# A change to a kernel

A Trainium2 kernel in raw Bass. Each change is traced through the code before it is run; then its result is given, and at the end why.

## The inputs

From the reference program:

~~~python
D_MODEL = 2048
BATCH = 1
SEQ = 256
DEPTH = 2
DEC_BATCH = 8
DEC_SEQ = 4
PAST_LEN = 1024
PAGE_SIZE = 128
D_A = D_MODEL // 2
A_GROUPS = 8
A_CHUNK = 128
B_HEADS = 8
B_HEAD_DIM = (D_MODEL // 2) // B_HEADS
D_B = B_HEADS * B_HEAD_DIM
MOBA_BLOCK = 256
MOBA_TOPK = 3
Q_BLOCK = 128
D_C = D_MODEL
CONV_W = 31
N_AB = (DEPTH + 1) // 2
N_CONV = DEPTH // 2
EPS = 1e-6
NEG = -1e30
kernel_name = 'hybrid_chunkmlp_moba_conformer_decode_step'
_drawn_inputs = setup_inputs
def setup_inputs(seed: int = 0) -> dict:
    key = jax.random.key(seed)
    ks = jax.random.split(key, 32)
    f = jnp.float32
    n_pages = PAST_LEN // PAGE_SIZE
    n_phys = (DEC_BATCH * n_pages * 5) // 4
    nrm = lambda k, s, sc: jax.random.normal(k, s, f) * sc
    d_ab_in = 3 * D_A + 4 * D_B
    perm = jax.random.permutation(ks[5], n_phys)[:DEC_BATCH * n_pages]
    return {
        'x_prompt': nrm(ks[0], (BATCH, SEQ, D_MODEL), 1.0),
        'x_sample': nrm(ks[1], (DEC_BATCH, DEC_SEQ, D_MODEL), 1.0),
        'cache_b_k': nrm(ks[2], (N_AB, n_phys, PAGE_SIZE, B_HEADS, B_HEAD_DIM), 1.0),
        'cache_b_v': nrm(ks[3], (N_AB, n_phys, PAGE_SIZE, B_HEADS, B_HEAD_DIM), 1.0),
        'state_c_conv': nrm(ks[4], (N_CONV, DEC_BATCH, CONV_W - 1, D_C), 0.5),
        'page_table': perm.reshape(DEC_BATCH, n_pages).astype(jnp.int32),
        'c_prompt': nrm(ks[6], (BATCH, D_MODEL), 1.0),
        'c_sample': nrm(ks[7], (DEC_BATCH, D_MODEL), 1.0),
        'ada_w': nrm(ks[8], (DEPTH, D_MODEL, 3 * D_MODEL), 0.5 * D_MODEL ** -0.5),
        'ada_b': nrm(ks[9], (DEPTH, 3 * D_MODEL), 0.01),
        'norm_g': 1.0 + nrm(ks[10], (DEPTH, D_MODEL), 0.05),
        'ab_w_in': nrm(ks[11], (N_AB, D_MODEL, d_ab_in), D_MODEL ** -0.5),
        'a_ln_g': 1.0 + nrm(ks[12], (N_AB, D_A), 0.05),
        'a_ln_b': nrm(ks[13], (N_AB, D_A), 0.05),
        'a_ws': nrm(ks[14], (N_AB, A_GROUPS, A_CHUNK, A_CHUNK), A_CHUNK ** -0.5),
        'a_bs': 1.0 + nrm(ks[15], (N_AB, A_GROUPS, A_CHUNK), 0.1),
        'ab_w_out': nrm(ks[16], (N_AB, D_A + D_B, D_MODEL), (D_A + D_B) ** -0.5),
        'c_w_in': nrm(ks[17], (N_CONV, D_MODEL, 3 * D_C), D_MODEL ** -0.5),
        'c_conv_w': nrm(ks[18], (N_CONV, CONV_W, D_C), CONV_W ** -0.5),
        'c_conv_b': nrm(ks[19], (N_CONV, D_C), 0.01),
        'c_ln_g': 1.0 + nrm(ks[20], (N_CONV, D_C), 0.05),
        'c_ln_b': nrm(ks[21], (N_CONV, D_C), 0.05),
        'c_w_out': nrm(ks[22], (N_CONV, D_C, D_MODEL), D_C ** -0.5),
        'final_norm_g': 1.0 + nrm(ks[23], (D_MODEL,), 0.05),
    }
def setup_inputs(seed=0):
    import zlib
    import numpy as np
    out = dict(_drawn_inputs(seed))
    spreads = {}
    factors = {'ada_b': 3.653, 'a_bs': 5.728, 'c_conv_b': 8.0, 'c_ln_g': 8.0, 'c_ln_b': 8.0}
    for name, (base, spread) in spreads.items():
        noise = np.random.default_rng([zlib.crc32(name.encode()), seed]).standard_normal(out[name].shape)
        drawn = base * np.exp(spread * noise) if base else spread * noise
        out[name] = __import__('jax').numpy.asarray(drawn.astype(out[name].dtype))
    for name, factor in factors.items():
        out[name] = (out[name] * factor).astype(out[name].dtype)
    return out
~~~

## The kernel

This version passes the check below. Parts that the changes do not touch are left out, as marked.

~~~python
from contextlib import ExitStack
import concourse.bass as bass
from concourse import mybir
F32 = mybir.dt.float32
F32R = mybir.dt.float32r
I32 = mybir.dt.int32
ACT = mybir.ActivationFunctionType
ALU = mybir.AluOpType
AX = mybir.AxisListType
P = 128
D = 2048
KC = D // P
SEQ = 256
NS, DS = 8, 4
SR0 = SEQ
R = SEQ + NS * DS
HEADS, HD = 8, 128
# ... lines 18 to 23 left out
CW = 31
HALO = CW - 1
NC9 = 1 + NS
EPS = 1e-6
NEG = -1e30
QSCALE = HD ** -0.5
SLOPES = [2.0 ** (-8.0 * (h + 1) / HEADS) for h in range(HEADS)]
PAIRS_QKV, PAIRS_REST, PAIRS_OUT, PAIRS_AB, PAIRS_Z = 12, 16, 8, 16, 8
P_AB = PAIRS_QKV + PAIRS_REST + PAIRS_OUT
# ... lines 33 to 39 stand in the diff
def trunk(nc, x_prompt, x_sample, cache_k, cache_v, state_conv, page_table, c_prompt, c_sample, ada_w, ada_b,
          norm_g, ab_w_in, a_ln_g, a_ln_b, a_ws, a_bs, ab_w_out, c_w_in, c_conv_w, c_conv_b, c_ln_g, c_ln_b,
          c_w_out, final_norm_g, y_prompt, y_sample, k_prompt, v_prompt, k_sample, v_sample, a_v_sample,
          conv_prompt, conv_sample):
    ada_v = ada_w.rearrange("l (k p) n -> l p k n", p=P)
    win_v = ab_w_in[0].rearrange("(k p) n -> p k n", p=P)
# ... lines 46 to 50 left out
    xp_v = x_prompt[0]
    xs_v = x_sample.rearrange("s i d -> (s i) d")
# ... lines 53 to 59 left out
    with ExitStack() as ctx:
        def sb(name, shape, dt=F32):
            return ctx.enter_context(nc.sbuf_tensor(name, shape, dt))
        def sem(name):
            return ctx.enter_context(nc.semaphore(name))
        XT = sb("XT", [P, KC, R])
        HH = sb("HH", [P, KC, R], F32R)
        HL = sb("HL", [P, KC, R], F32R)
        NACT = 56 * R
        ACTS = sb("ACTS", [P, NACT])
        WRAW = sb("WRAW", [P, 4, 4, 256])
        WHI = sb("WHI", [P, 4, 4, 256], F32R)
        WLO = sb("WLO", [P, 4, 4, 256], F32R)
        XR = sb("XR", [P, 4, 2048])
        CT = sb("CT", [P, KC, 32])
        ADA = sb("ADA", [P, 48, NC9])
        VT = sb("VT", [P, 208])
        IDENT = sb("IDENT", [P, P])
        ONES = sb("ONES", [P, P])
        SCR = sb("SCR", [P, 3 * R])
        CWT = sb("CWT", [P, KC, CW])
        RT = sb("RT", [P, 4])
        PS = ctx.enter_context(nc.psum_tensor("PS", [P, 8, 512], F32))
        ACC = [0, 1, 2, 3]
# ... lines 84 to 90 stand in the diff
        V_ALNG, V_ALNB = VT[:, 32:40], VT[:, 40:48]
        V_CB, V_CLNG, V_CLNB = VT[:, 48:64], VT[:, 64:80], VT[:, 80:96]
        V_FIN = VT[:, 96:112]
        V_ADAB = VT[:, 112:208]
        def A(lo, n, parts=P):
            return ACTS[0:parts, lo:lo + n]
        def chunks(first, n):
            return A(first * R, n * R).rearrange("p (c r) -> p c r", r=R)
        Q, K, V = chunks(0, 8), chunks(8, 8), chunks(16, 8)
        U, VA = chunks(32, 8), chunks(40, 8)
        KSM = A(15744, 160)
# ... lines 102 to 106 left out
        QROW, SLROW, SLOFF = KSM[:, 90:91], KSM[:, 91:92], KSM[:, 92:96]
        OMASK = KSM[:, 96:160].rearrange("p (b n) -> p b n", b=2)
# ... lines 109 to 117 stand in the diff
        ROWSEED = A(13824, P)
# ... lines 119 to 142 left out
        GP = SEQ + HALO + NS * EXPOS
        GLU = A(0, KC * GP).rearrange("p (c n) -> p c n", n=GP)
        Y = HF
        STROW = [GLU[0:120, :, HALO + P * t:HALO + P * t + P] for t in range(2)]
        EX = A(HOFF + KC * R, EXPOS * TAPROWS).rearrange("p (o l) -> p o l", l=TAPROWS)
# ... lines 148 to 154 stand in the diff
        s_setup_pe = sem("setup_transposed")
        s_setup_cp = sem("setup_copied")
        s_silu, s_crow = sem("cond_silu"), sem("cond_loaded")
# ... lines 158 to 164 left out
            "final_by_dve", "y_stored"))
# ... lines 166 to 175 stand in the diff
        s_act, s_dve, s_pool = sem("act_chain"), sem("dve_chain"), sem("pool_chain")
        s_stat, s_root = sem("statistic_ready"), sem("root_ready")
        s_rowt, s_rowc, s_rowc2 = sem("kv_rows_turned"), sem("kv_rows_copied"), sem("kv_rows_out")
        s_qs = sem("q_scaled")
# ... lines 180 to 203 left out
        xt_tr, xt_cp, acc_part = sem("x_turned"), sem("x_copied"), sem("partial_sums_taken")
        x_sq, x_diag, x_rb, s_sc = sem("x_row_squares"), sem("x_factors_spread"), sem("x_factors_summed"), sem("scale_ready")
        s_cw, s_cwt = sem("conv_weights_loaded"), sem("conv_weights_turned")
        s_xn = sem("x_times_factor")
# ... lines 208 to 215 left out
        def link(eng, who, ins):
            chain_n[who] += 1
            ins.then_inc(chain_sem[who], 1)
            eng.wait_ge(chain_sem[who], chain_n[who])
        def bc(ap, shape):
            return ap.to_broadcast(shape)
        def part(ap):
            return ap.rearrange("p c (s i) -> p c s i", i=DS)
        def store(eng, dst, src):
# ... lines 225 to 232 stand in the diff
                return win_v, 4 * (i % 4), 256 * col
# ... lines 234 to 243 stand in the diff
                act.wait_ge(w_used, i - 3)
            act.activation(WHI[:, i % 4], WRAW[:, i % 4], ACT.Copy).then_inc(w_hi, 1)
        def lo(eng, i):
            c = i % 4
            eng.wait_ge(w_hi, i + 1)
            eng.tensor_tensor(WLO[:, c], WRAW[:, c], WHI[:, c].bitcast(F32), ALU.subtract).then_inc(w_lo[c], 1)
        def product(pe, i, kk, n, k, banks, start, stop, read=None):
            c, out = i % 4, PS[:, banks[n], 0:R]
            whi, wlo = WHI[:, c, kk, n * P:(n + 1) * P], WLO[:, c, kk, n * P:(n + 1) * P]
            first = pe.matmul(out, whi, HH[:, k, :], start=start, stop=False)
            if read is not None:
                first.then_inc(read, 1)
            pe.matmul(out, whi, HL[:, k, :], start=False, stop=False)
            return pe.matmul(out, wlo, HH[:, k, :], start=False, stop=stop)
# ... lines 258 to 264 stand in the diff
                pe.wait_ge(w_lo[i % 4], i // 4 + 1)
            last = product(pe, i, kk, g % 2, 4 * c + kk, bank_pair(job), c == 0 and kk == 0, c == 3 and kk == 3, read)
            if g == 7:
                last.then_inc(w_used, 1)
        def rest_chunk(pe, n):
            for g in range(8):
                rest_part(pe, n, g)
# ... lines 272 to 278 stand in the diff
                pe.wait_ge(s_hl, KC + k + 1)
                for n in range(2):
                    last = product(pe, i, kk, n, k, bank_pair(q), h == 0 and kk == 0, h == 1 and kk == 3)
            last.then_inc(w_used, 1)
            if block is not None:
                ada_sum(pe, 16 + block, block, M1)
        def load_pair(sp, p, w_v, col):
            for c in range(4):
                sp.wait_ge(w_lo[c], p)
                sp.dma_start(WRAW[:, c], w_v[:, 4 * c:4 * c + 4, col:col + 256]).then_inc(w_raw[c], 16)
# ... lines 289 to 294 left out
        def products(pe, p, parity, inputs, turn=None):
            pe.wait_ge(acc_free, JO + p - 1)
            for c in range(4):
# ... lines 298 to 303 left out
                last.then_inc(w_used, 1)
                if c == 1 and turn is not None:
                    final_turn(pe, turn)
        def need(x, c):
            return 32 * min(x, 16) + 64 * max(0, min(x, 32) - 16) + 32 * max(0, x - 32)
# ... lines 309 to 315 stand in the diff
                             ada_v[layer, :, k:k + 2, col:col + 512]).then_inc(x_rdy[c], 16)
        def load_ada4(sp, x, a):
            for c in range(4):
                load_ada(sp, x, a, c)
        def ada_quarter(pe, x, a, bank, c):
            if a and c == 0:
                pe.wait_ge(ada_done, a)
            pe.wait_ge(x_rdy[c], need(x + 1, c))
            for kk in range(4):
                src = XR[:, c, kk * 512:(kk + 1) * 512].rearrange("p (m j b) -> p j m b", m=4, j=4)
                for j in range(4):
                    dst = PS[32 * j:32 * j + 32, bank, 0:P].rearrange("p (m b) -> p m b", m=4)
                    last = pe.matmul(dst, CT[:, 4 * c + kk, :], src[:, j],
                                     start=c == 0 and kk == 0, stop=c == 3 and kk == 3)
            last.then_inc(x_used[c], 1)
        def ada_sum(pe, x, a, bank, between=None):
            for c in range(4):
                ada_quarter(pe, x, a, bank, c)
# ... lines 334 to 376 stand in the diff
            link(dve, "dve", dve.tensor_tensor(sc, sc, bc(V_NORM[:, 16 * layer:16 * layer + 16].unsqueeze(2), [P, 16, NC9]), ALU.mult))
        def add_gated(dve, used, parity, n, seq):
            dve.wait_ge(w_used, used)
# ... lines 380 to 390 left out
            dve.tensor_tensor(xs, acc, xs, ALU.add).then_inc(s_res, 1)
            dve.wait_ge(s_res, seq + 1)
            dve.sem_inc(acc_free, 1)
        def root(act, n):
            act.wait_ge(s_stat, n)
            act.activation(RB, RB, ACT.Sqrt).then_inc(s_root, 1)
        def lo_part(dve, src, k, dst, count):
# ... lines 398 to 409 stand in the diff
                            (a_ln_b.rearrange("l (k p) -> (l k) p", p=P), 8),
                            (c_conv_b.rearrange("l (k p) -> (l k) p", p=P), 16),
# ... lines 412 to 441 stand in the diff
                pe.wait_ge(xt_cp, k - 3)
            for t, rows in ((0, P), (1, P), (2, NS * DS)):
# ... lines 444 to 522 stand in the diff
                link(dve, "dve", dve.tensor_scalar(OTMP[:, b, :], IOTA4, QROW, None, ALU.is_le))
            link(dve, "dve", dve.tensor_tensor(OTMP, OTMP, OMASK, ALU.mult))
            link(dve, "dve", dve.tensor_scalar(OTMP, OTMP, -NEG, NEG, ALU.mult, ALU.add))
            for n in range(NBLK):
                dve.tensor_scalar(SLOFF[:, n:n + 1], SLROW, float(BLOCK * n), None, ALU.mult)
# ... lines 528 to 551 stand in the diff
            pool.affine_select(out=IDENT[:], in_=IDENT[:], compare_op=ALU.not_equal, fill=1.0, base=0,
                               pattern=[[-1, P]], channel_multiplier=1).then_inc(s_ident, 1)
            pool.memset(ONES[:], 1.0).then_inc(s_ident, 1)
            pool.memset(RT[:, 3:4], EPS)
            pool.memset(RT[:, 0:3], 1.0).then_inc(s_ident, 1)
# ... lines 557 to 569 left out
                    last = pool.memset(OMASK[32 * j:32 * j + 32, b, DS * s:DS * s + DS], 1.0)
# ... lines 571 to 576 stand in the diff
                                         allow_small_or_imprecise_dtypes=True))
            pool.affine_select(out=PMASK[:, 0:P], in_=PMASK[:, 0:P], compare_op=ALU.is_ge, fill=-1e33, base=0,
                               pattern=[[-1, P]], channel_multiplier=1)
# ... lines 580 to 653 stand in the diff
# ... lines 654 to 656 left out
        def row_fill(pe, f):
            t, rt, half = FILLS[f]
            rows = P if rt < 2 else NS * DS
# ... lines 660 to 715 left out
        def prompt_out(pe, g):
# ... lines 717 to 724 left out
            pe.matmul(PS[:, M3, P:2 * P], v0, pt[:, P:2 * P], start=True, stop=False)
# ... lines 726 to 740 stand in the diff
            pe.wait_ge(ada_done, 12)
# ... lines 742 to 801 left out
        def prompt_take(dve, g):
            dve.wait_ge(s_po, g + 1)
            dve.tensor_copy(Q[:, g, 0:SEQ], PS[:, M3, 0:SEQ]).then_inc(s_pf, 1)
        def prompt_dve(dve):
            row_copy(dve, 7).then_inc(s_rowc2, 1)
# ... lines 807 to 816 stand in the diff
# ... lines 817 to 899 left out
        def k_pe(pe):
# ... lines 901 to 930 left out
# ... lines 931 to 937 stand in the diff
            act.wait_ge(zt_rdy, x + 1)
            act.sem_inc(acc_free, 1)
# ... lines 940 to 960 left out
        def row_exp(act, b):
            act.wait_ge(s_max, b + 1)
            act.activation(SROW, SROW, ACT.Exp, bias=NMAX, accum_out=ZSUM).then_inc(s_exp, 1)
        def k_act(act):
            act.wait_ge(s_kv, 16 * 5)
            act.wait_ge(s_po, HEADS)
            for u in range(8):
                for c in range(4):
                    k_save(act, u, c, 0)
                    if c % 2 == 0:
                        hi(act, 67 + 2 * u + c // 2)
# ... lines 972 to 978 stand in the diff
# ... lines 979 to 1163 left out
                    last.then_inc(g_vt, 1)
# ... lines 1165 to 1171 stand in the diff
            act.wait_ge(w_used, 109 + k // 4)
            act.wait_ge(zt_use, 5 + k // 2)
            act.activation(HH[:, k, :], VA[:, k, :], ACT.Copy).then_inc(s_hh, 1)
# ... lines 1175 to 1212 left out
        def mix_samples(dve):
# ... lines 1214 to 1216 left out
            for s in range(DS):
# ... lines 1218 to 1222 left out
                if s:
                    link(dve, "dve", dve.tensor_tensor(MIXS[:, :, :, s:], MIXS[:, :, :, s:], MIXT[:, :, :, s:], ALU.add))
# ... lines 1225 to 1231 stand in the diff
            va = VA[:, 2 * x:2 * x + 2, :]
# ... lines 1233 to 1433 left out
        def norm1_act(act):
# ... lines 1435 to 1446 left out
            act.wait_ge(w_used, 4 * P_AB)
            for k in range(KC):
                if k == 2:
                    state_copy(act, 5)
                if k == 4:
                    hi(act, 4 * P_AB + 2)
                    state_copy(act, 6)
                    state_copy(act, 7)
                if k == 8:
                    hi(act, 4 * P_AB + 3)
                act.wait_ge(s_hf, 4 + (k + 1 if k < 4 else k // 4 + 4))
                act.activation(HH[:, k, :], HF[:, k, :], ACT.Identity, bias=ADA[:, k, 0:1]).then_inc(s_hh, 1)
        def norm1_dve(dve):
            rb = PS[:, M2, 0:R]
            dve.wait_ge(s_root, 3)
            dve.reciprocal(rb, RB).then_inc(s_stat, 1)
            dve.wait_ge(s_stat, 3)
            def samples(q):
                hs = HF[:, 4 * q:4 * q + 4, SR0:R]
# ... lines 1466 to 1792 left out
        def out1_dve(dve):
# ... lines 1794 to 1817 left out
            dst, src, rows, rt = row_view(9)
            dve.tensor_scalar(dst, src, RT[:, 0:1], None, ALU.mult).then_inc(f_end0, 1)
            dve.tensor_scalar(YROW[2][:, 0:1536], YROW[2][:, 0:1536], RT[0:NS * DS, 2:3], None, ALU.mult)
            dst, src, rows, rt = row_view(11)
            dve.tensor_scalar(dst, src, RT[0:rows, 2:3], None, ALU.mult).then_inc(f_end0, 1)
        def out1_pool(pool):
# ... lines 1824 to 1827 left out
            for s in range(NS):
# ... lines 1829 to 1844 stand in the diff
# ... lines 1845 to 1976 left out
~~~

## The check

Each version is built for the chip and then run in the instruction-level simulator with its race detector on. The run must end, and the outputs must be finite and agree with the reference within bounds. A version can fail by a data race, a semaphore race, a deadlock, NaN or inf, wrong values, a read of memory that it has not written, or a refusal by the build. The simulator fills memory that was never written with NaN and refuses most reads of bytes that still belong to an earlier tile.

## Change 1, to the kernel above

~~~diff
--- before.py
+++ after.py
@@ -33,7 +33,9 @@
 P_Z = P_AB + PAIRS_AB
 P_OUT1 = P_Z + PAIRS_Z
 NQKV = 4 * PAIRS_QKV
-JO = NQKV + 16 + 16 - P_AB
+NPART = 2 * NQKV
+JO = NPART + 16 + 16 - P_AB
+QKV_ORDER = (4, 5, 6, 7, 0, 1, 2, 3, 8, 9, 10, 11)
 X_AB, A_AB = 36, 20
 TAPROWS = 72
 EXPOS = HALO + DS
@@ -84,7 +86,6 @@
         M0, M1, M2, M3 = 4, 5, 6, 7
         RB = SCR[:, 0:R]
         SQ = [SCR[:, R:2 * R], SCR[:, 2 * R:3 * R]]
-        ADAS = SCR[:, R:R + 512]
         ADAT = SCR[:, R:R + P]
         RZ = RT[:, 0:2]
         V_NORM = VT[:, 0:32]
@@ -109,9 +110,9 @@
         PST = A(15904, 16)
         PTAB = A(16064, 64, 1).bitcast(I32)
         XROW = [A(0, D), A(2048, D), A(4096, D, 32)]
-        CROW = A(6144, D, 32)
+        CONDS, CONDP = A(7424, P), A(7552, P, KC)
         VROWS1, VROWS2 = A(8192, P, 112), A(8320, P, 96)
-        CWROW = A(4608, CW * P, KC)
+        CWROW = A(6912, 512, 124).rearrange("p (t c) -> p t c", t=4)
         HOFF = KC * (SEQ + HALO + NS * EXPOS)
         HF = A(HOFF, KC * R).rearrange("p (c r) -> p c r", r=R)
         DIAG = A(13536, R)
@@ -148,7 +149,7 @@
         Z = XR[:].rearrange("p a n -> p (a n)")[:, 0:KC * R].rearrange("p (c r) -> p c r", r=R)
         YROW = [A(HOFF, D), A(HOFF + D, D), A(HOFF + 2 * D, D, 32)]
         s_rows = [sem(f"rows_loaded{t}") for t in range(3)]
-        s_cz = sem("crow_zeroed")
+        s_cz = sem("cond_zeroed")
         s_vec = sem("vectors_loaded")
         s_ptab = sem("page_table_loaded")
         s_ident = sem("identity_built")
@@ -166,10 +167,10 @@
         w_raw = [sem(f"w_raw{c}") for c in range(4)]
         w_lo = [sem(f"w_lo{c}") for c in range(4)]
         w_hi, w_used = sem("w_hi"), sem("w_used")
-        acc_free = sem("acc_free")
+        acc_free, s_half = sem("acc_free"), sem("half_chunk_done")
         x_rdy = [sem(f"x_rdy{c}") for c in range(4)]
         x_used = [sem(f"x_used{c}") for c in range(4)]
-        ada_cp, ada_tr, ada_part, ada_done = sem("ada_copied"), sem("ada_turned"), sem("ada_reduced"), sem("ada_done")
+        ada_tr, ada_done = sem("ada_turned"), sem("ada_done")
         s_sq, s_sqmm, va_sum = sem("squares_ready"), sem("squares_summed"), sem("va_chunks_added")
         s_pen = sem("penalty_added")
         s_hf, s_hh, s_hl = sem("rows_normalised"), sem("input_hi"), sem("input_lo")
@@ -225,8 +226,6 @@
             eng.dma_start(dst, src).then_inc(s_out, 16)
             OUTS[0] += 1
         def w_src(i):
-            if i < 48:
-                return win_v, 4 * (i // 12), 256 * (12 + i % 12)
             if i < 112:
                 r = (i - 48) // 4
                 col = (4 + r, 24 + r - 4, r - 8, 8 + r - 12)[r // 4]
@@ -234,10 +233,17 @@
             x, h = (i - 112) // 2 % 8, (i - 112) % 2
             return wout_v, 8 * ((i - 112) // 16) + 4 * h, 256 * x
         def w_load(sp, i):
-            c, (view, k, col) = i % 4, w_src(i)
+            c = i % 4
             if i >= 4:
                 sp.wait_ge(w_lo[c], i // 4)
-            sp.dma_start(WRAW[:, c], view[:, k:k + 4, col:col + 256]).then_inc(w_raw[c], 16)
+            if i < NQKV:
+                k, col = 2 * (i // 6), 256 * (12 + QKV_ORDER[2 * (i % 6)])
+                sp.dma_start(halves(WRAW, c), win_v[:, k:k + 2, col:col + 512]).then_inc(w_raw[c], 16)
+            else:
+                view, k, col = w_src(i)
+                sp.dma_start(WRAW[:, c], view[:, k:k + 4, col:col + 256]).then_inc(w_raw[c], 16)
+        def halves(w, c):
+            return w[:, c].rearrange("p k n -> p (k n)").rearrange("p (k n) -> p k n", k=2)
         def hi(act, i):
             act.wait_ge(w_raw[i % 4], 16 * (i // 4) + 16)
             if i >= 4:
@@ -258,7 +264,7 @@
         def bank_pair(job):
             return ACC[0:2] if job % 2 == 0 else ACC[2:4]
         def rest_part(pe, n, g, read=None):
-            i, job, c, kk = 48 + n, 48 + n // 4, n % 4, g // 2
+            i, job, c, kk = 48 + n, NPART + n // 4, n % 4, g // 2
             if g == 0:
                 if c == 0:
                     pe.wait_ge(acc_free, job - 1)
@@ -272,7 +278,7 @@
         def out_chunk(pe, y, block=None):
             i, q, h = 112 + y, y // 2, y % 2
             if h == 0:
-                pe.wait_ge(acc_free, 64 + q - 1)
+                pe.wait_ge(acc_free, NPART + 16 + q - 1)
             pe.wait_ge(w_lo[i % 4], i // 4 + 1)
             for kk in range(4):
                 k = 8 * (q // 8) + 4 * h + kk
@@ -309,7 +315,13 @@
         def load_ada(sp, x, a, c):
             if x:
                 sp.wait_ge(x_used[c], x)
-            layer, col = (0, 512 * (a // 2 + 4 * (a % 2))) if a < 8 else (0, 512 * a) if a < 12 else (1, 512 * (a - 12))
+            if a < 8:
+                for part_of in range(2):
+                    col = D * part_of + 256 * a
+                    sp.dma_start(XR[:, c, :].rearrange("p (k n) -> p k n", k=4)[:, :, 256 * part_of:256 * part_of + 256],
+                                 ada_v[0, :, 4 * c:4 * c + 4, col:col + 256]).then_inc(x_rdy[c], 16)
+                return
+            layer, col = (0, 512 * a) if a < 12 else (1, 512 * (a - 12))
             for half in range(2):
                 k = 4 * c + 2 * half
                 sp.dma_start(XR[:, c, half * 1024:(half + 1) * 1024].rearrange("p (k n) -> p k n", k=2),
@@ -334,43 +346,19 @@
                 if between is not None:
                     between(c)
         def ada_home(dve, x, a, bank):
-            b, layer = (a // 2 + 4 * (a % 2), 0) if a < 8 else (a, 0) if a < 12 else (a - 12, 1)
             dve.wait_ge(x_used[3], x + 1)
             dve.transpose(ADAT, PS[:, bank, 0:P]).then_inc(ada_tr, 1)
             dve.wait_ge(ada_tr, a + 1)
+            if a < 8:
+                dst, bias = (t.rearrange("p (t c) r -> p t c r", t=2)[:, :, 2 * a:2 * a + 2] for t in
+                             (ADA[:, 0:32, :], bc(V_ADAB[:, 0:32].unsqueeze(2), [P, 32, NC9])))
+                src = ADAT.rearrange("p (t c r) -> p t c r", t=2, c=2)[:, :, :, 0:NC9]
+                dve.tensor_tensor(dst, src, bias, ALU.add).then_inc(ada_done, 1)
+                return
+            b, layer = (a, 0) if a < 12 else (a - 12, 1)
             bias = V_ADAB[:, 48 * layer + 4 * b:48 * layer + 4 * b + 4]
             dve.tensor_tensor(ADA[:, 4 * b:4 * b + 4, :], ADAT.rearrange("p (m r) -> p m r", m=4)[:, :, 0:NC9],
                               bc(bias.unsqueeze(2), [P, 4, NC9]), ALU.add).then_inc(ada_done, 1)
-        def first_sum(pe, x, a, bank, between=None):
-            if a:
-                pe.wait_ge(ada_done, a)
-            for c in range(4):
-                pe.wait_ge(x_rdy[c], need(x + 1, c))
-                for kk in range(4):
-                    last = pe.matmul(PS[32 * kk:32 * kk + 32, bank, :], CT[:, 4 * c + kk, :],
-                                     XR[:, c, kk * 512:(kk + 1) * 512], start=c == 0, stop=c == 3)
-                last.then_inc(x_used[c], 1)
-                if between is not None:
-                    between(c)
-        def first_copy(act, x, a, bank):
-            act.wait_ge(x_used[3], x + 1)
-            if a:
-                act.wait_ge(ada_tr, a)
-            act.activation(ADAS, PS[:, bank, :], ACT.Copy).then_inc(ada_cp, 1)
-        def first_turn(pe, a):
-            pe.wait_ge(ada_cp, a + 1)
-            for m in range(4):
-                last = pe.transpose(PS[:, M1, m * P:(m + 1) * P], ADAS[:, m * P:(m + 1) * P], IDENT[:])
-            last.then_inc(ada_tr, 1)
-        def first_home(dve, a):
-            b = 4 * a
-            dve.wait_ge(ada_tr, a + 1)
-            dst = ADA[:, 4 * b:4 * b + 4, :]
-            src = PS[:, M1, :].rearrange("p (m j r) -> p m r j", m=4, j=4)[:, :, 0:NC9, :]
-            dve.tensor_reduce(dst, src, AX.X, ALU.add).then_inc(ada_part, 1)
-            dve.wait_ge(ada_part, a + 1)
-            bias = V_ADAB[:, 4 * b:4 * b + 4]
-            dve.tensor_tensor(dst, dst, bc(bias.unsqueeze(2), [P, 4, NC9]), ALU.add).then_inc(ada_done, 1)
         def scale_times_gain(dve, layer):
             sc = ADA[:, 16:32, :]
             link(dve, "dve", dve.tensor_scalar(sc, sc, 1.0, None, ALU.add))
@@ -398,12 +386,25 @@
             dve.wait_ge(s_hh, count + 1)
             dve.tensor_tensor(HL[:, dst, :], src[:, k, :], HH[:, dst, :].bitcast(F32), ALU.subtract).then_inc(s_hl, 1)
         def start_act(act):
-            act.wait_ge(s_cz, 1)
-            act.dma_start(CROW[0:1, :], c_prompt).then_inc(s_crow, 16)
-            act.dma_start(CROW[1:NC9, :], c_sample).then_inc(s_crow, 16)
-            act.dma_start(XROW[0], xp_v[0:P]).then_inc(s_rows[0], 16)
-            act.dma_start(XROW[1], xp_v[P:2 * P]).then_inc(s_rows[1], 16)
-            act.dma_start(XROW[2], xs_v).then_inc(s_rows[2], 16)
+            act.dma_start(CONDS, c_sample.rearrange("s (k p) -> (s k) p", p=P)).then_inc(s_crow, 16)
+            act.dma_start(CONDP, c_prompt.rearrange("s (k p) -> (s k) p", p=P)).then_inc(s_crow, 16)
+            act.wait_ge(s_ident, 2)
+            act.activation(SCR[:, 0:1], ONES[:, 0:1], ACT.Silu)
+            act.wait_ge(s_crow, 32)
+            act.activation(CONDS, CONDS, ACT.Silu)
+            act.activation(CONDP, CONDP, ACT.Silu).then_inc(s_silu, 1)
+            act.wait_ge(s_ident, 3)
+            for t, rows in ((0, P), (1, P), (2, NS * DS)):
+                act.wait_ge(s_rows[t], 16)
+                if t == 2:
+                    act.wait_ge(x_sq, 1)
+                act.activation(XSQ[t], XROW[t], ACT.Square, accum_out=RT[0:rows, t:t + 1]).then_inc(x_sq, 1)
+            hi(act, 0)
+            act.wait_ge(s_stat, 1)
+            act.activation(RT[:, 0:3], RT[:, 0:3], ACT.Sqrt).then_inc(s_root, 1)
+            modulate(act, 0)
+            hi(act, 1)
+        def small_loads(sp):
             at = 0
             for t, rows in ((norm_g.rearrange("l (k p) -> (l k) p", p=P), 32),
                             (a_ln_g.rearrange("l (k p) -> (l k) p", p=P), 8),
@@ -412,30 +413,12 @@
                             (c_ln_g.rearrange("l (k p) -> (l k) p", p=P), 16),
                             (c_ln_b.rearrange("l (k p) -> (l k) p", p=P), 16),
                             (final_norm_g.rearrange("(k p) -> k p", p=P), 16)):
-                act.dma_start(VROWS1[at:at + rows, :], t).then_inc(s_vec, 16)
+                sp.dma_start(VROWS1[at:at + rows, :], t).then_inc(s_vec, 16)
                 at += rows
-            act.dma_start(VROWS2, ada_b.rearrange("l (k p) -> (l k) p", p=P)).then_inc(s_vec, 16)
-            act.dma_start(PTAB, page_table.rearrange("(a s) t -> a (s t)", a=1)).then_inc(s_ptab, 16)
-            act.wait_ge(s_crow, 32)
-            act.activation(CROW, CROW, ACT.Silu).then_inc(s_silu, 1)
-            act.wait_ge(s_ident, 3)
-            for t, rows in ((0, P), (1, P), (2, NS * DS)):
-                act.wait_ge(s_rows[t], 16)
-                if t == 2:
-                    act.wait_ge(x_sq, 1)
-                act.activation(XSQ[t], XROW[t], ACT.Square, accum_out=RT[0:rows, t:t + 1]).then_inc(x_sq, 1)
-            act.wait_ge(s_stat, 1)
-            act.activation(RT[:, 0:3], RT[:, 0:3], ACT.Sqrt).then_inc(s_root, 1)
-            first_copy(act, 0, 0, M0)
-            hi(act, 0)
-            act.wait_ge(xt_tr, KC)
-            act.wait_ge(s_setup_pe, 2)
-            act.dma_start(CWROW.rearrange("k (w p) -> k w p", p=P),
-                          c_conv_w[0].rearrange("w (k p) -> k w p", p=P)).then_inc(s_cw, 16)
-            first_copy(act, 1, 1, M0)
-            modulate4(act, 0)
-            for i in range(1, 4):
-                hi(act, i)
+            sp.dma_start(VROWS2, ada_b.rearrange("l (k p) -> (l k) p", p=P)).then_inc(s_vec, 16)
+            sp.dma_start(CWROW, c_conv_w[0].rearrange("w (k p) -> (w k) p", p=P).rearrange("(t r) p -> r t p", t=4)
+                         ).then_inc(s_cw, 16)
+            sp.dma_start(PTAB, page_table.rearrange("(a s) t -> a (s t)", a=1)).then_inc(s_ptab, 16)
         XSQ = [A(HOFF, D), A(HOFF + D, D), A(HOFF, D, NS * DS)]
         def x_turn(pe, k):
             if k >= 4:
@@ -444,79 +427,90 @@
                 last = pe.transpose(PS[:, ACC[k % 4], t * P:t * P + rows], XROW[t][:, k * P:(k + 1) * P],
                                     IDENT[0:rows, 0:rows])
             last.then_inc(xt_tr, 1)
+        def keep_warm(pe, bank, count):
+            for _ in range(count):
+                pe.matmul(PS[:, bank, 0:P], ONES[:], ONES[:], start=True, stop=True)
         def start_pe(pe):
-            pe.wait_ge(s_ident, 3)
+            pe.wait_ge(s_ident, 2)
+            keep_warm(pe, M1, 12)
             pe.wait_ge(s_silu, 1)
-            for k in range(KC):
-                last = pe.transpose(PS[:, M3, k * 32:(k + 1) * 32], CROW[:, k * P:(k + 1) * P], IDENT[0:32, 0:32])
-            last.then_inc(s_setup_pe, 1)
+            pe.transpose(PS[:, M3, 0:P], CONDS, IDENT[:])
+            pe.transpose(PS[:, M3, P:P + KC], CONDP, IDENT[0:KC, 0:KC]).then_inc(s_setup_pe, 1)
+            keep_warm(pe, M1, 16)
+            for t in range(3):
+                pe.wait_ge(s_rows[t], 16)
+            for k in range(8):
+                x_turn(pe, k)
             pe.wait_ge(s_setup_cp, 1)
-            def between(c):
-                if c == 2:
-                    for t in range(3):
-                        pe.wait_ge(s_rows[t], 16)
-                    for k in range(4):
-                        x_turn(pe, k)
-            first_sum(pe, 0, 0, M0, between)
-            for k in range(4, 8):
+            ada_quarter(pe, 0, 0, M0, 0)
+            for k in range(8, 13):
+                x_turn(pe, k)
+            ada_quarter(pe, 0, 0, M0, 1)
+            for k in range(13, KC):
                 x_turn(pe, k)
             pe.wait_ge(s_vec, 8 * 16)
             pe.transpose(PS[:, M2, 0:112], VROWS1, IDENT[0:112, 0:112])
             pe.transpose(PS[:, M2, 112:208], VROWS2, IDENT[0:96, 0:96]).then_inc(s_setup_pe, 1)
-            for k in range(8, KC):
-                x_turn(pe, k)
-            first_turn(pe, 0)
             pe.wait_ge(s_consts, 1)
-            pe.wait_ge(s_setup_cp, 2)
-            pe.transpose(PS[:, M2, 0:P], ROWSEED, IDENT[:]).then_inc(s_setup_pe, 1)
+            pe.transpose(PS[:, M2, 256:384], ROWSEED, IDENT[:]).then_inc(s_setup_pe, 1)
             pe.wait_ge(x_diag, 1)
             for t, rows in ((0, P), (1, P), (2, NS * DS)):
                 last = pe.matmul(PS[:, M3, t * P:t * P + rows], ONES[0:rows, :], DIAG[0:rows, t * P:t * P + rows],
                                  start=True, stop=True)
             last.then_inc(x_rb, 1)
-            first_sum(pe, 1, 1, M0)
-            first_turn(pe, 1)
+            ada_quarter(pe, 0, 0, M0, 2)
+            pe.wait_ge(s_cw, 16)
+            for t in range(4):
+                last = pe.transpose(PS[:, M1, 124 * t:124 * t + 124], CWROW[:, t, :], IDENT[0:124, 0:124])
+            last.then_inc(s_cwt, 1)
+            ada_quarter(pe, 0, 0, M0, 3)
+            pe.wait_ge(xt_cp, KC)
+            keep_warm(pe, ACC[3], 24)
         def x_copy(dve, k):
             dve.wait_ge(xt_tr, k + 1)
             dve.tensor_copy(XT[:, k, :], PS[:, ACC[k % 4], 0:R]).then_inc(xt_cp, 1)
-        def x_scaled(dve, kg):
-            ks = slice(4 * kg, 4 * kg + 4)
-            dve.tensor_tensor(HF[:, ks, :], XT[:, ks, :], bc(RB.unsqueeze(1), [P, 4, R]), ALU.mult).then_inc(s_xn, 1)
+        def x_scaled(dve, k, n):
+            ks = slice(k, k + n)
+            dve.tensor_tensor(HF[:, ks, :], XT[:, ks, :], bc(RB.unsqueeze(1), [P, n, R]), ALU.mult).then_inc(s_xn, n)
         def start_dve(dve):
-            dve.memset(CROW, 0.0).then_inc(s_cz, 1)
+            dve.memset(CT[:], 0.0).then_inc(s_cz, 1)
             dve.wait_ge(s_setup_pe, 1)
-            dve.tensor_copy(CT[:], PS[:, M3, :].rearrange("p (k c) -> p k c", c=32)).then_inc(s_setup_cp, 1)
-            for k in range(8):
+            dve.wait_ge(s_cz, 1)
+            dve.tensor_copy(CT[:, :, 1:NC9], PS[:, M3, 0:P].rearrange("p (s k) -> p k s", k=KC))
+            dve.tensor_copy(CT[:, :, 0:1], PS[:, M3, P:P + KC].unsqueeze(2)).then_inc(s_setup_cp, 1)
+            for k in range(12):
                 x_copy(dve, k)
-            dve.wait_ge(s_setup_pe, 2)
-            dve.tensor_copy(VT[:], PS[:, M2, 0:208]).then_inc(s_setup_cp, 1)
             dve.wait_ge(x_sq, 3)
             link(dve, "dve", dve.tensor_scalar(RT[:, 0:3], RT[:, 0:3], 1.0 / D, EPS, ALU.mult, ALU.add))
             dve.reciprocal(RT[:, 0:3], RT[:, 0:3]).then_inc(s_stat, 1)
-            for k in range(8, KC):
+            for k in range(12, KC):
                 x_copy(dve, k)
             dve.wait_ge(s_root, 1)
             for t, rows in ((0, P), (1, P), (2, NS * DS)):
                 last = dve.tensor_scalar(DIAG[0:rows, t * P:t * P + rows], IDENT[0:rows, 0:rows], RT[0:rows, t:t + 1], None,
                                          ALU.mult)
             last.then_inc(x_diag, 1)
-            first_home(dve, 0)
             dve.wait_ge(s_setup_pe, 3)
-            dve.tensor_copy(QROW, PS[:, M2, 0:1])
-            link(dve, "dve", dve.tensor_copy(SLROW, PS[:, M2, 32:33]))
+            link(dve, "dve", dve.tensor_copy(VT[:], PS[:, M2, 0:208]))
+            sb1 = V_ADAB[:, 16:32]
+            dve.tensor_scalar(sb1, sb1, 1.0, None, ALU.add).then_inc(s_setup_cp, 1)
             dve.wait_ge(x_rb, 1)
             link(dve, "dve", dve.tensor_copy(RB, PS[:, M3, 0:R]))
             dve.wait_ge(xt_cp, KC)
-            x_scaled(dve, 0)
-            first_home(dve, 1)
-            scale4(dve, 0)
-            for k in range(4):
+            x_scaled(dve, 0, 2)
+            dve.tensor_copy(QROW, PS[:, M2, 256:257])
+            link(dve, "dve", dve.tensor_copy(SLROW, PS[:, M2, 288:289]))
+            dve.wait_ge(s_cwt, 1)
+            dve.tensor_copy(CWT[:], PS[:, M1, 0:KC * CW].rearrange("p (w k) -> p k w", k=KC)).then_inc(s_setup_cp, 1)
+            dve.wait_ge(s_setup_cp, 3)
+            ada_home(dve, 0, 0, M0)
+            scale(dve, 0)
+            lows(dve, 0)
+            lo(dve, 1)
+            x_scaled(dve, 2, 2)
+        def lows(dve, a):
+            for k in (2 * a, 2 * a + 1):
                 lo_part(dve, HF, k, k, k)
-            for i in range(1, 4):
-                lo(dve, i)
-            for kg in range(1, 4):
-                x_scaled(dve, kg)
-            own_mask(dve)
         def own_mask(dve):
             dve.wait_ge(s_consts, 2)
             for b in range(2):
@@ -528,24 +522,23 @@
             for b in range(2):
                 last = dve.scalar_tensor_tensor(OMASK[:, b, :], IOTA4, SLROW, OTMP[:, b, :], ALU.mult, ALU.add)
             last.then_inc(s_setup_cp, 1)
-        def scale4(dve, kg):
-            ks = slice(4 * kg, 4 * kg + 4)
-            sc = ADA[:, 16 + 4 * kg:20 + 4 * kg, :]
-            dve.wait_ge(ada_done, 2 * kg + 2)
-            link(dve, "dve", dve.tensor_scalar(sc, sc, 1.0, None, ALU.add))
-            dve.tensor_tensor(sc, sc, bc(V_NORM[:, ks].unsqueeze(2), [P, 4, NC9]), ALU.mult).then_inc(s_sc, 1)
-            dve.wait_ge(s_sc, kg + 1)
-            dve.wait_ge(s_xn, kg + 1)
+        def scale(dve, a):
+            ks = slice(2 * a, 2 * a + 2)
+            sc = ADA[:, 16 + 2 * a:18 + 2 * a, :]
+            dve.wait_ge(ada_done, a + 1)
+            dve.tensor_tensor(sc, sc, bc(V_NORM[:, ks].unsqueeze(2), [P, 2, NC9]), ALU.mult).then_inc(s_sc, 1)
+            dve.wait_ge(s_sc, a + 1)
+            dve.wait_ge(s_xn, 2 * a + 2)
             hs = part(HF[:, ks, SR0:R])
-            link(dve, "dve", dve.tensor_tensor(hs, hs, bc(sc[:, :, 1:NC9].unsqueeze(3), [P, 4, NS, DS]), ALU.mult))
-            dve.tensor_tensor(hs, hs, bc(ADA[:, ks, 1:NC9].unsqueeze(3), [P, 4, NS, DS]), ALU.add).then_inc(s_hf, 1)
-        def modulate4(act, kg):
-            act.wait_ge(s_sc, kg + 1)
-            act.wait_ge(s_xn, kg + 1)
-            for k in range(4 * kg, 4 * kg + 4):
+            link(dve, "dve", dve.tensor_tensor(hs, hs, bc(sc[:, :, 1:NC9].unsqueeze(3), [P, 2, NS, DS]), ALU.mult))
+            dve.tensor_tensor(hs, hs, bc(ADA[:, ks, 1:NC9].unsqueeze(3), [P, 2, NS, DS]), ALU.add).then_inc(s_hf, 1)
+        def modulate(act, a):
+            act.wait_ge(s_sc, a + 1)
+            act.wait_ge(s_xn, 2 * a + 2)
+            for k in (2 * a, 2 * a + 1):
                 link(act, "act", act.activation(HF[:, k, 0:SEQ], HF[:, k, 0:SEQ], ACT.Identity,
                                                 bias=ADA[:, k, 0:1], scale=ADA[:, 16 + k, 0:1]))
-                act.wait_ge(s_hf, kg + 1)
+                act.wait_ge(s_hf, a + 1)
                 act.activation(HH[:, k, :], HF[:, k, :], ACT.Copy).then_inc(s_hh, 1)
         def start_pool(pool):
             link(pool, "pool", pool.memset(IDENT[:], 0.0))
@@ -571,6 +564,8 @@
             link(pool, "pool", last)
             pool.sem_inc(s_consts, 1)
             lo(pool, 0)
+            for i in range(6, NQKV):
+                lo(pool, i)
             pool.wait_ge(s_hl, KC)
             pool.iota(PMASK[:, 0:P], [[1, P]], base=0, channel_multiplier=-1, allow_small_or_imprecise_dtypes=True)
             link(pool, "pool", pool.iota(PMASK[:, P:384], [[1, 2 * P]], base=-P, channel_multiplier=-1,
@@ -580,74 +575,89 @@
             pool.affine_select(out=PMASK[:, P:384], in_=PMASK[:, P:384], compare_op=ALU.is_ge, fill=-1e33, base=P,
                                pattern=[[-1, 2 * P]], channel_multiplier=1).then_inc(s_pm, 1)
         PART_SETS = [ACC[0:2], ACC[2:4], [M2, M3]]
-        SUM_AT = {3: 2, 8: 3, 13: 4, 19: 5, 25: 6, 31: 7, 37: 8, 41: 9, 45: 10}
-        def part_set(i):
-            return PART_SETS[i % 3 if i < NQKV - PAIRS_QKV else i % 2]
+        SUM_AT = {4: 1, 9: 2, 14: 3, 19: 4, 24: 5, 29: 6, 34: 7, 38: 8, 42: 9, 46: 10}
+        SINGLE = NPART - PAIRS_QKV
+        def part_set(q):
+            return PART_SETS[q % 3 if q < SINGLE else q % 2]
         def part_products(pe, i):
-            kg, j = i // PAIRS_QKV, i % PAIRS_QKV
-            if i >= 3:
-                pe.wait_ge(acc_free, i - 2 if i < NQKV - PAIRS_QKV + 2 else i - 1)
-            pe.wait_ge(w_lo[i % 4], i // 4 + 1)
-            for kk in range(4):
-                if j == 0:
-                    pe.wait_ge(s_hl, 4 * kg + kk + 1)
-                for n in range(2):
-                    last = product(pe, i, kk, n, 4 * kg + kk, part_set(i), kk == 0, kk == 3)
-            last.then_inc(w_used, 1)
+            g, c = i // 6, i % 4
+            whi, wlo = halves(WHI, c), halves(WLO, c)
+            pe.wait_ge(w_lo[c], i // 4 + 1)
+            for pair in range(2):
+                q = 2 * i + pair
+                if q >= 3:
+                    pe.wait_ge(acc_free, q - 2 if q < SINGLE + 2 else q - 1)
+                for kk in range(2):
+                    k = 2 * g + kk
+                    if i % 6 == 0:
+                        pe.wait_ge(s_hl, k + 1)
+                    for n in range(2):
+                        out = PS[:, part_set(q)[n], 0:R]
+                        at = slice((2 * pair + n) * P, (2 * pair + n + 1) * P)
+                        pe.matmul(out, whi[:, kk, at], HH[:, k, :], start=kk == 0, stop=False)
+                        pe.matmul(out, whi[:, kk, at], HL[:, k, :], start=False, stop=False)
+                        last = pe.matmul(out, wlo[:, kk, at], HH[:, k, :], start=False, stop=kk == 1)
+                last.then_inc((s_half, w_used)[pair], 1)
             if i in SUM_AT:
                 ada_sum(pe, SUM_AT[i], SUM_AT[i], M0)
-        def part_out(dve, i):
-            kg, j = i // PAIRS_QKV, i % PAIRS_QKV
-            dve.wait_ge(w_used, i + 1)
-            dst = A(2 * j * R, 2 * R).rearrange("p (c r) -> p c r", r=R)
-            src = PS[:, part_set(i)[0]:part_set(i)[0] + 2, 0:R]
-            if kg == 0:
-                dve.tensor_copy(dst, src).then_inc(acc_free, 1)
-            else:
-                if j < 2:
-                    dve.wait_ge(acc_free, PAIRS_QKV * kg)
-                dve.tensor_tensor(dst, src, dst, ALU.add).then_inc(acc_free, 1)
+        def part_view(q):
+            j = QKV_ORDER[q % PAIRS_QKV]
+            return (A(2 * j * R, 2 * R).rearrange("p (c r) -> p c r", r=R),
+                    PS[:, part_set(q)[0]:part_set(q)[0] + 2, 0:R])
+        def part_first(act, q):
+            act.wait_ge((s_half, w_used)[q % 2], q // 2 + 1)
+            dst, src = part_view(q)
+            act.activation(dst, src, ACT.Copy).then_inc(acc_free, 1)
+        def part_add(dve, q):
+            dve.wait_ge((s_half, w_used)[q % 2], q // 2 + 1)
+            if q % PAIRS_QKV == 0:
+                dve.wait_ge(acc_free, q)
+            dst, src = part_view(q)
+            dve.tensor_tensor(dst, src, dst, ALU.add).then_inc(acc_free, 1)
         def qkv_pe(pe):
             for i in range(NQKV):
                 part_products(pe, i)
-                if i == 4:
-                    pe.wait_ge(s_cw, 16)
-                    pe.wait_ge(acc_free, 3)
-                    for w in range(CW):
-                        last = pe.transpose(PS[:, M3, w * KC:(w + 1) * KC], CWROW[:, w * P:(w + 1) * P], IDENT[0:KC, 0:KC])
-                    last.then_inc(s_cwt, 1)
-                    pe.wait_ge(s_setup_cp, 4)
                 if i >= 45:
-                    pe.wait_ge(acc_free, 44)
+                    pe.wait_ge(acc_free, SINGLE + 4)
                     row_fill(pe, 2 * (i - 45))
                     row_fill(pe, 2 * (i - 45) + 1)
         def qkv_act(act):
             for i in range(NQKV):
-                hi(act, i + 4)
-                if i in (8, 20, 32):
-                    modulate4(act, i // PAIRS_QKV + 1)
+                if i < 6:
+                    part_first(act, 2 * i)
+                    hi(act, i + 2)
+                    part_first(act, 2 * i + 1)
+                if i >= 5:
+                    for n in {5: (8,), 6: (9, 10), 7: (11,)}.get(i, (i + 4,)):
+                        hi(act, n)
+                if i in SUM_AT and SUM_AT[i] < 8:
+                    modulate(act, SUM_AT[i])
                 if i >= 45:
                     row_copy(act, 2 * (i - 45)).then_inc(s_rowc, 1)
         def qkv_dve(dve):
             for i in range(NQKV):
-                kg, j = i // PAIRS_QKV, i % PAIRS_QKV
-                part_out(dve, i)
-                lo(dve, i + 4)
-                if i == 3:
-                    dve.wait_ge(s_cwt, 1)
-                    dve.tensor_copy(CWT[:], PS[:, M3, 0:KC * CW].rearrange("p (w k) -> p k w", k=KC)).then_inc(s_setup_cp, 1)
-                if i == 8 or i - 1 in SUM_AT and i != 9:
-                    a = SUM_AT[i if i == 8 else i - 1]
+                if i < 4:
+                    lo(dve, i + 2)
+                    if i < 3:
+                        x_scaled(dve, 4 * i + 4, 4)
+                    else:
+                        own_mask(dve)
+                if i >= 6:
+                    part_add(dve, 2 * i)
+                    part_add(dve, 2 * i + 1)
+                if i >= 44:
+                    lo(dve, i + 4)
+                if i in SUM_AT:
+                    a = SUM_AT[i]
                     ada_home(dve, a, a, M0)
-                    if i in (8, 20, 32):
-                        scale4(dve, kg + 1)
-                if kg < 3 and 9 <= j <= 10:
-                    for k in (4 * kg + 2 * j - 14, 4 * kg + 2 * j - 13):
-                        lo_part(dve, HF, k, k, k)
-                if 40 <= i < 44:
-                    q = Q[:, 2 * (i - 40):2 * (i - 40) + 2, :]
-                    dve.wait_ge(acc_free, i - 3)
-                    dve.tensor_scalar(q, q, QSCALE, None, ALU.mult).then_inc(s_qs, 1)
+                    if a < 8:
+                        scale(dve, a)
+                        lows(dve, a)
+                if i == 46:
+                    dve.wait_ge(acc_free, SINGLE + 8)
+                    for j in range(4):
+                        q = Q[:, 2 * j:2 * j + 2, :]
+                        dve.tensor_scalar(q, q, QSCALE, None, ALU.mult).then_inc(s_qs, 1)
                 if i >= 45:
                     row_copy(dve, 2 * (i - 45) + 1).then_inc(s_rowc2, 1)
         FILLS = [(K, 2, 0), (K, 2, 1), (K, 0, 0), (K, 0, 1), (K, 1, 0), (K, 1, 1),
@@ -726,15 +736,15 @@
             pe.matmul(PS[:, M3, P:2 * P], v1, pt[:, 2 * P:384], start=False, stop=True).then_inc(s_po, 1)
         def prompt_pe(pe):
             rest_chunk(pe, 0)
-            pe.wait_ge(acc_free, 46)
+            pe.wait_ge(acc_free, NPART - 2)
             row_fill(pe, 6)
             row_fill(pe, 7)
             rest_chunk(pe, 1)
             row_fill(pe, 8)
-            pe.wait_ge(acc_free, 48)
+            pe.wait_ge(acc_free, NPART)
             row_fill(pe, 9)
+            rest_chunk(pe, 2)
             ada_sum(pe, 11, 11, M1)
-            rest_chunk(pe, 2)
             row_fill(pe, 10)
             row_fill(pe, 11)
             rest_chunk(pe, 3)
@@ -807,10 +817,10 @@
             lo(dve, 52)
             row_copy(dve, 9).then_inc(s_rowc2, 1)
             lo(dve, 53)
-            ada_home(dve, 11, 11, M1)
             row_copy(dve, 11).then_inc(s_rowc2, 1)
             link(dve, "dve", dve.memset(QM, 0.0))
             mask_q(dve, 1)
+            ada_home(dve, 11, 11, M1)
             lo(dve, 54)
             va_out(dve, 0)
             dve.wait_ge(s_pm, 1)
@@ -931,7 +941,7 @@
             k_scores(pe, 7, 3)
         def silu_zt(act, job, x):
             act.wait_ge(w_used, 48 + 4 * (job - 47))
-            act.wait_ge(acc_free, job)
+            act.wait_ge(acc_free, NQKV + job)
             if x:
                 act.wait_ge(zt_use, x)
             act.activation(ZT, PS[:, bank_pair(job)[0]:bank_pair(job)[0] + 2, 0:R], ACT.Silu).then_inc(zt_rdy, 1)
@@ -972,7 +982,7 @@
                     k_save(act, u, c, 2)
                     if u < 2 and c % 2:
                         x = 2 * u + c // 2
-                        act.wait_ge(acc_free, 49 + x)
+                        act.wait_ge(acc_free, NPART + 1 + x)
                         act.activation(VA[:, 2 * x:2 * x + 2, :], VA[:, 2 * x:2 * x + 2, :], ACT.Gelu_apprx_tanh).then_inc(g_act, 1)
                     if u in (2, 4, 6) and c == 0:
                         silu_zt(act, 51 + u // 2, u // 2 - 1)
@@ -1165,7 +1175,7 @@
         def gelu_u(act, x):
             job = 56 + x
             act.wait_ge(w_used, 48 + 4 * (job - 47))
-            act.wait_ge(acc_free, job)
+            act.wait_ge(acc_free, NQKV + job)
             act.activation(U[:, 2 * x:2 * x + 2, :], PS[:, bank_pair(job)[0]:bank_pair(job)[0] + 2, 0:R],
                            ACT.Gelu_apprx_tanh).then_inc(acc_free, 1)
         def ya_hi(act, k):
@@ -1225,7 +1235,7 @@
             link(dve, "dve", dve.tensor_tensor(vs, MIXS, bc(BSB[:, :, 0:DS].unsqueeze(2), [P, GC, NS, DS]), ALU.add))
         def times_u(dve, x):
             va = VA[:, 2 * x:2 * x + 2, :]
-            dve.wait_ge(acc_free, 57 + x)
+            dve.wait_ge(acc_free, NPART + 9 + x)
             dve.wait_ge(g_mr, 4)
             link(dve, "dve", dve.tensor_tensor(va, va, U[:, 2 * x:2 * x + 2, :], ALU.mult))
         def times_za(dve, x):
@@ -1829,16 +1839,25 @@
                 store(pool, conv_sample[0, s, HALO - DS:HALO, :], CPROW[HALO + DS * s:HALO + DS * s + DS])
         @block.sync
         def _(sp):
+            sp.dma_start(XROW[0], xp_v[0:P]).then_inc(s_rows[0], 16)
+            sp.dma_start(XROW[1], xp_v[P:2 * P]).then_inc(s_rows[1], 16)
+            sp.dma_start(XROW[2], xs_v).then_inc(s_rows[2], 16)
+            small_loads(sp)
+            w_load(sp, 0)
             load_ada4(sp, 0, 0)
-            w_load(sp, 0)
-            load_ada4(sp, 1, 1)
-            i = 1
-            for a, upto in ((2, 5), (3, 11), (4, 16), (5, 21), (6, 27), (7, 33), (8, 39), (9, 45), (10, 49), (11, 53),
+            w_load(sp, 1)
+            w_load(sp, 2)
+            i = 3
+            for a, upto in ((1, 3), (2, 9), (3, 14), (4, 19), (5, 24), (6, 29), (7, 34), (8, 39), (9, 43), (10, 47), (11, 51),
                             (12, 57), (13, 60), (14, 63), (15, 66)):
                 while i < upto:
                     w_load(sp, i)
                     i += 1
-                load_ada4(sp, a, a)
+                for c in range(4):
+                    load_ada(sp, a, a, c)
+                    if a < 11 and c < 3:
+                        w_load(sp, i)
+                        i += 1
             for i in range(66, 69):
                 w_load(sp, i)
             sp.wait_ge(s_ptab, 16)
~~~

### Trace

1. The diff in its order.
   - Constants: `NPART = 96`, `JO = 128 - 36 = 92`, `QKV_ORDER` puts K first.
   - `ADAS` goes. `CROW` becomes `CONDS`/`CONDP`, `CWROW` moves to 6912, and `s_half` is added while `ada_cp` and `ada_part` go.
   - `w_load` fetches 2 k-chunks by 512 columns for i<48. `rest_part`, `out_chunk` and later waits are shifted by 48.
   - `load_ada`/`ada_home`: blocks a<8 carry 256 shift and 256 scale columns. The `first_*` helpers go.
   - `start_*`: vectors load on SP, `keep_warm` is added, transposes are reordered, CWT moves from bank M3 to M1.
   - `scale`/`modulate` work on two chunks. Pool takes `lo` 6..47. Parts become 96 half jobs with ACT copying q<12.
   - `prompt_*`: sum and home 11 move. SP interleaves weight and ADA loads.

2. Buffers. Q, K, V end at 24*288 = 6912. `CWROW` is 6912..7424, `CONDS` 7424..7552, `CONDP` 7552..7680, VROWS 8192..8448, HF 8928..13536, DIAG to 13824, ROWSEED to 13952. XROW ends at 6144. None of the startup tiles overlap. XROW lies under Q/K/V, and the first write there is `part_first(act, 0)`, which waits for `s_half` from PE after every `x_turn`. ACT's own squares come earlier in its queue, and `start_act` then waits for `s_stat` 1, which DVE raises after its wait for `x_sq` 3. Closed.

3. Conditioning layout. CONDS row is s*16+k; its transpose read as `"p (s k) -> p k s"` gives [P,16,8] for `CT[:, :, 1:NC9]`. CONDP gives column 0. Are columns 9..31 written? `dve.memset(CT[:], 0.0)` does it, with `s_cz` waited before the copies. PE reads CT after `s_setup_cp` 1. M3 is reused for `x_rb` after that same wait.

4. Vectors and taps. `s_vec` receives seven loads plus ada_b, 8*16. `c_conv_w` as (w k) rows, 496 = 4*124, lands as [124,4,128]; transposed column 124t+r equals 16w+k, matching `"p (w k) -> p k w"`. M1 previously holds only `keep_warm` results, which nobody reads. CWT is read after `s_cwt`, and the next printed M1 write, sum 11, waits for `ada_done` 11, which DVE raises after that read.

5. Does the removed `s_setup_cp` 2 wait expose M2? The vector transposes fill 0:208 and ROWSEED 256:384, while DVE waits `s_setup_pe` 3 before any read. QROW and SLROW are columns 256 and 288, the old 0 and 32 shifted. PE next writes M2/M3 at q=2, without an `acc_free` wait. However, i=0 waits `s_hl`, and `lo_part` follows those reads on DVE's queue. Closed.

6. ADA blocks. XR columns per k are 256 shift then 256 scale, so m=0,1 is shift and m=2,3 scale. The 32x32 transpose yields partition 32j+b, column 32m+r. `"p (t c r)"` with t=2, c=2 goes to chunks 16t+2a+c. `x_rdy` gets two increments of 16 per block, as `need` expects. The +1 of the scale is now put into `V_ADAB[:, 16:32]`, after a linked VT copy, and `s_setup_cp` 3 is waited before `ada_home(dve, 0, ...)`. Layer 1 uses index 48 up and keeps its own +1. `ada_tr` is now incremented by DVE alone.

7. Is `then_inc(s_xn, n)` with n of 2 or 4 sound? Values go 2, 4, 8, 12, 16; `scale(a)` and `modulate(a)` wait 2a+2. The counts agree. The Trainium skill's page "Trainium Kernel Development and Optimization" says compute semaphores go by 1. The printed code does not show whether the builder takes a larger step, so this stays a residual doubt rather than a finding.

8. Weights. For i=0 the load is k 0:2, columns 256*16 to +512, hence pairs 4 and 5; i=47 is k 14:16, pairs 10 and 11. `halves` views 1024 elements as 2x512 on both sides. `hi` runs 0,1, then 2..7 for i<6, then 8, 9, 10, 11, 12..51: none missed. `lo` runs 0 on Pool, 1..5 on DVE, 6..47 on Pool, 48..51 on DVE. Can two engines race on one `w_lo`? `lo` 4 needs `hi` 4, which needs load 4, which waits `w_lo[0]` 1, so increments are ordered.

9. PSUM parts. q waits `acc_free` q-2, freeing q-3. At q=84, set 0 was last used by 81 and the wait is 82; q=85 needs 83 and waits 83; q=86 switches to q-1 = 85, freeing 84. M2/M3 end with q=83, and `row_fill` waits 88. K is q=84..87, so 88 is also the right data. Q is 88..91, and scaling waits 92. V is 92..95, with waits 94 and 96 for its halves.

10. Could ACT and DVE both increment `acc_free` unordered? ACT owns 0..11. DVE's q=12 has `dve.wait_ge(acc_free, q)`, so all ACT copies are complete before the first add. At later multiples of 12 the same wait orders the read of the previous sums. `s_half` and `w_used` each rise once per i, matching q//2+1.

11. Deadlock trips. Load 5 needs `lo` 1, which follows `ada_home` 0; that needs only ADA 0, already queued. Sum 1 at i=4 needs ADA 1, behind loads 3..5. Sum 2 at i=9 needs its last quarter behind load 11, which needs `lo` 7, hence `hi` 7 and `w_used` 4: met. Sum 10 at i=46 sits behind load 49, needing `lo` 45 and `w_used` 42. Group g starts at i=6g, and lows(g) are made at 4, 9, ... 34, before 42. `modulate` on ACT comes after `hi` i+4, so PE is never starved.

12. Prompt move. Sum 11 follows chunk 2; chunk 2 needs `lo` 50, done at DVE i=46. DVE's copy 11 waits for fill 11 behind sum 11, which needs `ada_done` 11 from i=46. Loads 52..56 need at most `lo` 52. `hi` 54 needs chunk 2. No cycle appears.

13. Shifted waits. Parity of `bank_pair` is unchanged since 96 and 48 are both even. `NQKV + job` and `NPART + ...` add 48 everywhere printed. Uses of `acc_free` in left-out lines cannot be checked.

14. No fault follows from the steps. The riskiest new access is DVE's accumulation over ACT's copies, closed by `dve.wait_ge(acc_free, q)` at q=12. The doubts left are the step sizes in step 7 and the hidden lines. The forecast is a pass.

Verdict before the run: it passes the check (chance of passing: 80 in 100).

### Result

The version failed with a data race.

~~~text
RaceCondition: Single-core race (core 0)
WRITE(ACTS) without proper synchronization with prior op READ(ACTS) which is Activation instruction #370, but this WRITE is only synchronized with Activation instructions through #364.
Prior Instruction I-15138 : ACT Activation wait:S[rows_normalised]>=5 out=[dt.float32r@HH_set:[[4608, 128], [1, 288]]] in=[dt.float32@ACTS_set+8928:[[16128, 128], [1, 288]], dt.float32@ADA_set:[[432, 128], [1, 1]], 1, 0] func=ActivationFunctionType.Identity  update:S[input_hi]++1
Current Instruction I-17301 : DVE TensorTensor wait:S[statistic_ready]>=3 out=[dt.float32@ACTS_set+9184:[[16128, 128], [288, 4], [1, 32]]] in=[dt.float32@ACTS_set+9184:[[16128, 128], [288, 4], [1, 32]], dt.float32@PS_set+3328:[[4096, 128], [0, 4], [1, 32]]] op=AluOpType.mult  update:S[dve_chain]++1
~~~

## Trying a fix

The message names an ACT Identity activation that reads HF chunk 0 (ACTS 8928, 288 columns) after `rows_normalised` >= 5, and a DVE multiply by `rb` that writes 9184, the sample columns of chunks 0 to 3. The read is the k = 0 turn of `norm1_act`, whose wait is `4 + (k + 1 ...)`. The 4 stood for the four `s_hf` increments of `scale4`. The change calls `scale` for eight blocks, each with `.then_inc(s_hf, 1)`, so startup alone leaves 8. The waits for 5 to 8 then pass before any layer-1 row is normalised, and those for 9 to 11 pass four increments early. A repair can count from 8. Thinning startup's increments would break `modulate`, which waits for a + 1 per block. No other printed later wait uses `s_hf`, `s_sc` or `s_xn`.

~~~diff
--- before.py
+++ after.py
@@ -1465,5 +1465,5 @@
                 if k == 8:
                     hi(act, 4 * P_AB + 3)
-                act.wait_ge(s_hf, 4 + (k + 1 if k < 4 else k // 4 + 4))
+                act.wait_ge(s_hf, 8 + (k + 1 if k < 4 else k // 4 + 4))
                 act.activation(HH[:, k, :], HF[:, k, :], ACT.Identity, bias=ADA[:, k, 0:1]).then_inc(s_hh, 1)
         def norm1_dve(dve):
~~~

With base 8 the waits run 9 to 12 for k below 4 and 13 to 15 for the later groups, the old schedule shifted by the four added increments. The k = 0 read then follows layer 1's own first completion, not startup's. No memory is added. The risk is a left-out wait on `s_hf` that still counts from 4, or a later fault that this race hid; the expected seven layer-1 increments are likely unchanged. Chance of passing: 86 in 100.

The patched version passed the check.

The run confirms that base 8 removes the reported race and that nothing else in the check fails; the patched version was not run on a chip. The patch cures the fault: ACT waits for second-layer increments again, with no more order than before the change and no part of it given up. The forecast's seven layer-1 increments were a guess at left-out lines. The printed code shows no other place to mend.

## Why change 1 failed

A wait on a cumulative count must include every increment made before the ones it is meant for. The rule comes from the code and the message. Before the change, base 4 matched the four startup increments. The Trainium skill ("Trainium Architecture — The Big Picture") says engines run in parallel and synchronize only through semaphores. A chip could therefore turn unfinished rows into HH; not run there.

The trace in hindsight. No step visited `act.wait_ge(s_hf, 4 + (k + 1 if k < 4 else k // 4 + 4))` in `norm1_act`, although it is printed. Step 7 recounted `s_xn` (2, 4, 8, 12, 16) but not its neighbour `s_hf` in the same `scale`. Step 13 recounted only waits on `acc_free`. Carrying step 7's count over to `s_hf` and on to its later waits would have exposed the stale base.

Step 11's "`modulate` on ACT comes after `hi` i+4" is wrong at i = 4: there only `hi(act, 6)`, which is i+2, precedes it. That does not cause this failure. Step 2's "None of the startup tiles overlap" is also false, without harm: `XSQ` lies inside `HF`, and `XSQ[2]` starts where `XSQ[0]` does; the waits on `x_sq` order their writes. Step 7's doubt over increments of 2 and 4 is settled for the build and simulator: the patched version keeps them and passes.

To carry over. When a change alters how many times a semaphore is incremented, as in splitting four steps into eight, recount every later wait on that semaphore, including those in functions the diff does not touch.
